# A change to a kernel

A Trainium2 kernel in raw Bass for eight cores. Each change is traced through the code before it is run; then its result is given, and at the end why.

## The inputs

From the reference program:

~~~python
D_MODEL = 1024
BATCH = 2
SEQ = 8192
DEPTH = 1
MEM_LEN = 256
EPS = 1e-6
LRU_WIDTH = 512
LRU_BLOCKS = 8
LRU_BLOCK = LRU_WIDTH // LRU_BLOCKS
CONV_WIDTH = 4
LRU_C = 8.0
MLA_HEADS = 8
QK_NOPE = 64
QK_ROPE = 32
QK_HEAD = QK_NOPE + QK_ROPE
V_DIM = 64
Q_LORA = 256
KV_LORA = 128
MLA_WIDTH = MLA_HEADS * V_DIM
ROPE_THETA = 10000.0
Q_BLOCK = 128
MIX_WIDTH = LRU_WIDTH + MLA_WIDTH
OFF_Y = LRU_WIDTH
OFF_CQ = 2 * LRU_WIDTH
OFF_CKV = OFF_CQ + Q_LORA
OFF_KR = OFF_CKV + KV_LORA
IN_COLS = OFF_KR + QK_ROPE
MEM_HEADS = 4
MEM_HEAD_DIM = 128
MEM_WIDTH = MEM_HEADS * MEM_HEAD_DIM
D_FF = 2816
FFN_CONV = 3
def setup_inputs(seed: int = 0) -> dict:
    key = jax.random.key(seed)
    ks = iter(jax.random.split(key, 40))
    f32 = jnp.float32
    def w(shape, fan_in):
        return jax.random.normal(next(ks), (DEPTH,) + shape, f32) * (fan_in ** -0.5)
    def gain(shape):
        return 1.0 + 0.05 * jax.random.normal(next(ks), (DEPTH,) + shape, f32)
    def bias(shape):
        return 0.01 * jax.random.normal(next(ks), (DEPTH,) + shape, f32)
    x = jax.random.normal(next(ks), (BATCH, SEQ, D_MODEL), f32)
    mem = jax.random.normal(next(ks), (BATCH, MEM_LEN, D_MODEL), f32)
    positions = jnp.broadcast_to(jnp.arange(SEQ, dtype=jnp.int32)[None, :], (BATCH, SEQ))
    u = jax.random.uniform(next(ks), (DEPTH, 2, LRU_WIDTH), f32, 0.9, 0.999)
    s = u ** (1.0 / LRU_C)
    lru_lambda = jnp.log(s) - jnp.log1p(-s)
    return {
        "x": x,
        "mem": mem,
        "positions": positions,
        "attn_norm": gain((D_MODEL,)),
        "w_in": w((D_MODEL, IN_COLS), D_MODEL),
        "lru_conv_w": w((2, CONV_WIDTH, LRU_WIDTH), CONV_WIDTH),
        "lru_conv_b": bias((2, LRU_WIDTH)),
        "lru_w_a": w((2, LRU_BLOCKS, LRU_BLOCK, LRU_BLOCK), LRU_BLOCK),
        "lru_b_a": bias((2, LRU_WIDTH)),
        "lru_w_i": w((2, LRU_BLOCKS, LRU_BLOCK, LRU_BLOCK), LRU_BLOCK),
        "lru_b_i": bias((2, LRU_WIDTH)),
        "lru_lambda": lru_lambda,
        "q_a_norm": gain((Q_LORA,)),
        "w_uq": w((Q_LORA, MLA_HEADS * QK_HEAD), Q_LORA),
        "kv_a_norm": gain((KV_LORA,)),
        "w_ukv": w((KV_LORA, MLA_HEADS * (QK_NOPE + V_DIM)), KV_LORA),
        "mla_q_norm": gain((QK_HEAD,)),
        "mla_k_norm": gain((QK_HEAD,)),
        "lru_out_norm": gain((LRU_WIDTH,)),
        "mla_out_norm": gain((MLA_WIDTH,)),
        "w_out": w((MIX_WIDTH, D_MODEL), MIX_WIDTH),
        "mem_attn_norm": gain((D_MODEL,)),
        "mem_norm": gain((D_MODEL,)),
        "w_mem_q": w((D_MODEL, MEM_WIDTH), D_MODEL),
        "w_mem_kv": w((D_MODEL, 2 * MEM_WIDTH), D_MODEL),
        "mem_q_norm": gain((MEM_HEAD_DIM,)),
        "mem_k_norm": gain((MEM_HEAD_DIM,)),
        "w_mem_o": w((MEM_WIDTH, D_MODEL), MEM_WIDTH),
        "ffn_norm": gain((D_MODEL,)),
        "w_up": w((D_MODEL, 2 * D_FF), D_MODEL),
        "ffn_conv_w": w((FFN_CONV, 2 * D_FF), FFN_CONV),
        "ffn_conv_b": bias((2 * D_FF,)),
        "w_down": w((D_FF, D_MODEL), D_FF),
    }
~~~

## The kernel

This version passes the check below. Parts that the changes do not touch are left out, as marked.

~~~python
import numpy as np
from contextlib import ExitStack
import concourse.bass as bass
import concourse.mybir as mybir
from concourse.bass_utils import run_bass_kernel_spmd
F32 = mybir.dt.float32
BF16 = mybir.dt.bfloat16
I32 = mybir.dt.int32
AF = mybir.ActivationFunctionType
ALU = mybir.AluOpType
EPS = 1e-6
D = 1024
DFF = 2816
MEM = 256
class Signal:
    def __init__(self, st, nc, name, known, seen):
        self.s = st.enter_context(nc.semaphore("s_" + name))
        self.n = 0
        self.known = known.get(name, {})
        self.seen = seen.setdefault(name, {})
    def tick(self, *name):
        self.n += 1
        self.seen[name] = self.n
        return 1
    def tick16(self, *name):
        self.n += 16
        self.seen[name] = self.n
        return 16
    def at(self, *name):
        return self.known[name] if self.known else 1
def ffn_windows(CH):
    nw = -(-CH // 510)
    if CH % 512 == 0 and CH >= 512:
        nw = max(nw, 1)
    base = CH // nw
    rem = CH - base * nw
    sizes = [base + (1 if i < rem else 0) for i in range(nw)]
    starts = [sum(sizes[:i]) for i in range(nw)]
    return list(zip(starts, sizes))
# ... lines 40 to 42 left out
    def add(name, n):
        nonlocal c
        o[name] = (c, n)
        c += n
# ... lines 47 to 71 left out
PPL = pp_layout()
def build(CH):
    known = {}
    _write(CH, {}, known)
    return _write(CH, known, {})
def _write(CH, known, seen):
    NB = CH // 512
    NKEY = 4 * CH
    NKT = NKEY // 128
    NKB = NKEY // 512
    NOWN = CH + 2
    NTL = CH // 128
    WINS = ffn_windows(CH)
    nc = bass.Bass("TRN2", target_bir_lowering=False)
    def din(name, shape, dt=F32):
        return nc.dram_tensor(name, list(shape), dt, kind="ExternalInput").ap()
# ... lines 88 to 106 left out
    out_d = nc.dram_tensor("out", [CH, D], F32, kind="ExternalOutput").ap()
    with ExitStack() as st:
        ASZ = 53200
        arena = st.enter_context(nc.sbuf_tensor("arena", [128, ASZ], F32))
        psum = st.enter_context(nc.psum_tensor("psum", [128, 8 * 512], F32))
        ps = [psum[:, 512 * i:512 * (i + 1)] for i in range(8)]
        def sig(name):
            return Signal(st, nc, name, known, seen)
        regs = [[0, ASZ]]
        def words(n):
            for r in regs:
                if r[1] - r[0] >= n:
                    r[0] += n
                    return r[0] - n
            raise AssertionError(("no room in SBUF", n, regs))
        def f32(n):
            o = words(n)
            return arena[:, o:o + n]
        def bf(n):
            m = (n + 1) // 2
            o = words(m)
            return arena[:, o:o + m].bitcast(BF16)[:, 0:n]
        PP = f32(PPL["_n"])
        def ppc(name, i=0, rows=slice(0, 128)):
            o = PPL[name][0]
            return PP[rows, o + i:o + i + 1]
        CONST = f32(8)
# ... lines 134 to 136 left out
        GKS = CONST[:, 3:4]
        GQS = CONST[:, 4:5]
        NEGH = f32(8)
        POSH = f32(8)
        IDF = f32(128)
        IDENT = bf(128)
        ONESB = bf(128)
        ONESF = f32(128)
        LP = f32(192)
        lam_o, flg_o, ba_o, bi_o = (PPL[n][0] for n in ("lam", "flg", "ba", "bi"))
        fwo, fbo = PPL["fw"][0], PPL["fb"][0]
        CAR = f32(64)
        nt_o = regs[0][0]
        GBC = f32(D)
        NT_X = [f32(D) for _ in range(2)]
        NT_J = bf(D)
        NT_H = [bf(D) for _ in range(2)]
        NT_S = [f32(2) for _ in range(2)]
        POSB = [f32(512) for _ in range(2)]
# ... lines 156 to 159 left out
        RST = [f32(512) for _ in range(2)]
        CKSQ = bf(1024)
        LO3 = [x.rearrange("p k t -> p (k t)").bitcast(F32).rearrange("p (c t) -> p c t", c=4) for x in X3]
        U = RST
        regs[:] = [[nt_end, ASZ]]
        ckvn_o = regs[0][0]
        CKVN = bf(NKEY)
        KT = [bf(NKEY)]
# ... lines 168 to 172 left out
        QSTASH = KT[0].bitcast(F32)
# ... lines 174 to 179 left out
        LRB = f32(-(-(CH + 1) // -(-(CH + 1) // 512)))
# ... lines 181 to 184 left out
        xro_o = regs[0][0]
# ... lines 186 to 189 left out
        RSO = f32(NOWN)
        KRB = f32(512)
        ck_o = regs[0][0]
        CK = [f32(512) for _ in range(2)]
        LOSQ3 = arena[:, ck_o:ck_o + 1024].bitcast(BF16).rearrange("p (c t) -> p c t", c=4)
        XH3 = bf(8 * 2).rearrange("p (k t) -> p k t", k=8)
        XHSQ3 = bf(8 * 2).rearrange("p (k t) -> p k t", k=8)
        HE3 = f32(8).rearrange("p (c t) -> p c t", c=4)
        HESQ3 = bf(8).rearrange("p (c t) -> p c t", c=4)
        xr_o = regs[0][0]
        XR3 = [f32(4 * 515).rearrange("p (c t) -> p c t", c=4) for _ in range(2)]
        regs[0][0] = xr_o
        HF3 = bf(4 * (CH + 1)).rearrange("p (c t) -> p c t", c=4)
        STGX3 = arena[:, xro_o:xro_o + 8 * 672].rearrange("p (k c) -> p k c", k=8)
        STGY3 = arena[:, lru_o:lru_o + 8 * 768].rearrange("p (k c) -> p k c", k=8)
        regs[:] = [[keep_end, ASZ]]
        KM3 = bf(4 * MEM).rearrange("p (h t) -> p h t", h=4)
        VM3 = bf(2 * 512).rearrange("p (t c) -> p t c", t=2)
        hole_o = regs[0][0]
        oc_o = regs[0][0]
        OC = f32(1024)
        RK = [f32(NKT) for _ in range(2)]
        PHS, PH, OCH, OCR, GQK = f32(2 * NKT), bf(2 * NKT), f32(2), f32(2), f32(1)
        SQH = bf(2)
        SST, RTOK = f32(NTL + 1), f32(NTL + 1)
        wq_o = pass1_end
# ... lines 216 to 218 left out
        WUKV = bf(1024)
# ... lines 220 to 222 left out
        TAB = f32(NOWN)
# ... lines 224 to 226 left out
        KSQ = bf(NKEY)
# ... lines 228 to 230 left out
        QT = []
# ... lines 232 to 236 left out
        PT = [NT_X[i // 2].bitcast(BF16)[:, 1024 * (i % 2):1024 * (i % 2 + 1)] for i in range(4)]
        RB = GBC
        QAF, QE1, QE2 = (b.bitcast(F32) for b in (NT_J, NT_H[0], NT_H[1]))
        QRB = POSB[0]
        QDG = POSB[1]
        RQ = f32(4)
        SQQ = bf(512)
        SQO = bf(1024)
        WMQ3 = bf(8 * 512).rearrange("p (k c) -> p k c", k=8)
        DQM = [bf(512) for _ in range(2)]
# ... lines 247 to 251 left out
        MEMX = [f32(D) for _ in range(2)]
        regs[:] = [[xro_o, vv0_o]]
        GBM = f32(D)
# ... lines 255 to 259 left out
        XT = [arena[:, o:o + D] for o in xr_at]
# ... lines 261 to 271 left out
        DRB = [f32(512) for _ in range(2)]
        DRD = [f32(512) for _ in range(2)]
# ... lines 274 to 278 left out
        DSQ = [SQO[:, 512 * i:512 * i + 512] for i in range(2)]
# ... lines 280 to 283 left out
        ROUNDS = [4, 4, 4, 4, 4, 2]
        GP = 4
        NR = len(ROUNDS)
# ... lines 287 to 294 left out
        ECG = [NT_X[0][:, 0:512], NT_X[0][:, 512:1024], GBC[:, 0:512]]
        ECU = [NT_X[1][:, 0:512], NT_X[1][:, 512:1024], GBC[:, 512:1024]]
# ... lines 297 to 299 left out
        pos_in = [sig("pos_in%d" % i) for i in range(1)]
        p_mm, p_out, p_act, stash, q_tab = (sig(n) for n in ("p_mm", "p_out", "p_act", "stash", "q_tab"))
        wg_in = [sig("wg_in%d" % i) for i in range(2)]
        consts, ident, lp_act, lp = (sig(n) for n in ("consts", "ident", "lp_act", "lp"))
        n_sum, n_var, n_rstd, n_hb, n_tr, n_ht = (sig(n) for n in ("n_sum", "n_var", "n_rstd", "n_hb", "n_tr", "n_ht"))
        mk_mm, mk_sq, mk_ss, mk_rb, mk_done, mv_mm, mv_done = (sig(n) for n in ("mk_mm", "mk_sq", "mk_ss", "mk_rb", "mk_done", "mv_mm", "mv_done"))
        wx_in, wy_in, xh_in, wx_pad, wx, wy = (sig(n) for n in ("wx_in", "wy_in", "xh_in", "wx_pad", "wx", "wy"))
        wx2 = sig("wx2")
        xt_ld = [sig("xt_ld%d" % i) for i in range(2)]
        xsq, pj_mm, pj_out, nrm_mm, nrm_ln, nrm_rb, kvsq, krt, krsq, ckvn, cqn = (
            sig(n) for n in ("xsq", "pj_mm", "pj_out", "nrm_mm", "nrm_ln", "nrm_rb", "kvsq", "krt", "krsq", "ckvn", "cqn"))
        rope, sine, rtab, kr_e, car, halo = (sig(n) for n in ("rope", "sine", "rtab", "kr_e", "car", "halo"))
        conv, xcb, g_mm, g_t, g_e, g_s, g_i, g_b, scan, hf_out, lo_w, lo_sq, mixl, gelu, tap0 = (
            sig(n) for n in ("conv", "xcb", "g_mm", "g_t", "g_e", "g_s", "g_i", "g_b", "scan", "hf_out", "lo_w", "lo_sq", "mixl", "gelu", "tap0"))
        b_init, wqa, kt_rope = (sig(n) for n in ("b_init", "wqa", "kt_rope"))
        qk, ex, pv, acc_out, o_rec, o_mul, side = (sig(n) for n in ("qk", "ex", "pv", "acc_out", "o_rec", "o_mul", "side"))
        bk_mm, bk_sq, bk_ss, rk, bv_mm, bq_mm, bq_w, bq_ss, bq_rb, bq_pow, bq_bc, hs_mm, hs_ex, ho_mm, ho_w = (
            sig(n) for n in ("bk_mm", "bk_sq", "bk_ss", "rk", "bv_mm", "bq_mm", "bq_w", "bq_ss", "bq_rb", "bq_pow", "bq_bc", "hs_mm", "hs_ex", "ho_mm", "ho_w"))
        on_sq, on_ss, on_g, rtok, rsum, tailr = (sig(n) for n in ("on_sq", "on_ss", "on_g", "rtok", "rsum", "tailr"))
        wol_in, wom_in, cl_mm, cm_mm, cm_add = (sig(n) for n in ("wol_in", "wom_in", "cl_mm", "cm_mm", "cm_add"))
        xt_in = [sig("xt_in%d" % i) for i in range(4)]
        gb2_in, gb3_in, wmq_in, wmo_in = (sig(n) for n in ("gb2_in", "gb3_in", "wmq_in", "wmo_in"))
        dq_mm, dq_sq, dq_ss, dq_rb, dq, ds_mm, ds_ex, do_mm, dd_mm, d_rec, d_om, dm_mm, d_add, hnt = (
            sig(n) for n in ("dq_mm", "dq_sq", "dq_ss", "dq_rb", "dq", "ds_mm", "ds_ex", "do_mm", "dd_mm", "d_rec", "d_om", "dm_mm", "d_add", "hnt"))
        r1, r2, h1, h2, t1_mm, t1_out, t3_mm, t3_out, t3h_out = (
            sig(n) for n in ("r1", "r2", "h1", "h2", "t1_mm", "t1_out", "t3_mm", "t3_out", "t3h_out"))
# ... lines 326 to 330 left out
        KB = K1 + NB + 1
        NS = 3 * NB
        nwo = -(-(CH + 1) // 512)
        wsz = [(CH + 1) // nwo + (1 if i < (CH + 1) % nwo else 0) for i in range(nwo)]
        wins = [("slot", w // NB, w % NB, 512) for w in range(NS)]
        wins += [("fwd", 3, sum(wsz[:i]), wsz[i]) for i in range(nwo)]
        wins += [("bwd", 4, CH - sum(wsz[:i + 1]), wsz[i]) for i in range(nwo)]
        NL = len(wins)
        W0 = [0, NB, 2 * NB, NS, NS + nwo, NL]
        def blk(k):
            if k < K1:
                return "p", k // NB, k % NB * 512, 512
            if k < KB - 1:
                return "y", 3, (NB - 1 - (k - K1)) * 512, 512
            return "h", 3, CH, 2
        def units(k):
            return [("x", 0), ("x", 1), ("x", 2), ("x", 3), ("kv", 0), ("kr", 0)] if k < K1 else [
                ("y", 0), ("y", 1), ("y", 2), ("y", 3), ("cq", 0), ("cq", 1)]
        def x_of(k):
            return XH3 if k == KB - 1 else X3[k % 2]
        def tap_src(w, ct, tp):
            kind, _, t0, n = wins[w]
            if kind == "slot":
                return XR3[w % 2][:, ct, tp:tp + n]
            o = t0 + tp if kind == "fwd" else t0 + 6 - tp
            return XRO3[:, ct, o:o + n]
        def rstd_of(k):
            kind, s, t0, n = blk(k)
            return RST[k % 2][:, 0:n] if kind == "p" and s < 3 else RSO[:, t0:t0 + n]
        def norms(i):
            if 0 <= i + 1 < K1:
                yield "kv", i + 1
            elif K1 <= i + 1 < KB:
                yield "cq", i + 1
            if 0 <= i + 3 < K1 or i + 3 == KB - 1:
                yield "ss", i + 3
            if 0 <= i - 1 < NL and wins[i - 1][0] == "bwd":
                yield "lo", i - 1
            if i == NL + 1:
                yield "lo", NL
        A_ITERS = range(-5, NL + 3)
# ... lines 372 to 379 left out
        NP = CH // 1024
        NT_ALL = 8 * NP * NKT
# ... lines 382 to 410 left out
        def halo_steps(h):
            for j in range(hparts(h)):
                yield ("hq", h, j)
            yield None
            yield ("hs", h)
            yield None
            yield ("hx", h)
            yield None
            for j in range(hparts(h)):
                yield ("hp", h, j)
            yield None
            yield ("ho", h)
        def hparts(h):
            return 8 if h else 4
# ... lines 425 to 447 left out
        def attention_steps():
            for h in range(8):
# ... lines 450 to 452 left out
                for p in range(NP):
                    for t in range(NKT):
                        i = (h * NP + p) * NKT + t
                        Q = i // NKT
# ... lines 457 to 476 left out
        def last_side():
            order = [(NTL, 0), (NTL, 1)] + [(ti, half) for ti in range(NTL) for half in range(2)]
            room = 2 * NKT * NP // 2
            steps = [None] * (NP * NKT)
            first = NKT // 4
            for n, (ti, half) in enumerate(order):
                steps[first + n * (NP * NKT - first - 2) // len(order)] = ("cl", 7, ti, half)
            return steps
# ... lines 485 to 508 left out
        NU = 4 + NTL
        def unit(u):
            return (None, u, 2) if u < 4 else ((u - 4) // 4, u % 4, 512)
        def tile(ti):
            return (CH, 2, None) if ti == NTL else (ti * 128, 128, ti // 4)
# ... lines 514 to 546 left out
        def side_ready(pe, step):
            if side_before[step]:
                pe.wait_ge(side.s, side.at(*side_before[step]))
            else:
                pe.wait_ge(p_out.s, p_out.at("qn", nqb - 1))
        c_tiles = [(i * 128, 128) for i in range(NTL)] + [(CH, 2)]
        HS = 8 * NP * NKT - NP * NKT
        NW = len(WINS)
        E_ALL = 22 * NW
        def e_last(r):
            return (R0[r] + ROUNDS[r]) * NW - 1
        def e_steps():
            for r in range(NR + 1):
                downs = [("dn", r - 1, ti, half) for ti in range(NTL) for half in range(2)] if r else []
                ups = ROUNDS[r] * NW if r < NR else 0
                done = 0
                for k in range(ups):
                    yield ("up", r, k // NW, k % NW, R0[r] * NW + k)
                    while done < len(downs) and done < max(0, k - 1) * len(downs) // (ups - 2):
                        yield downs[done]
                        done += 1
                yield from downs[done:]
        def end_of_stage(e, no):
            e.drain().then_inc(stage_end.s, 1)
            e.wait_ge(stage_end.s, 5 * no)
        def tr_bank(i):
            return ps[6 + i % 2]
        def norm_sum(act, i, x, n):
            if i:
                act.wait_ge(n_sum.s, n_sum.at(i - 1))
            act.activation(out=NT_J[0:n], in_=x, func=AF.Square, accum_out=NT_S[i % 2][0:n, 0:1]).then_inc(n_sum.s, n_sum.tick(i))
        def norm_var(dve, i, n):
            dve.wait_ge(n_sum.s, n_sum.at(i))
            dve.tensor_scalar(out=NT_S[i % 2][0:n, 1:2], in0=NT_S[i % 2][0:n, 0:1], scalar1=1.0 / D, scalar2=EPS, op0=ALU.mult,
                              op1=ALU.add).then_inc(n_var.s, n_var.tick(i))
        def norm_scale(dve, i, x, n, gb):
            rs = NT_S[i % 2][0:n, 1:2]
            dve.wait_ge(n_rstd.s, n_rstd.at(i))
            if i >= 2:
                dve.wait_ge(n_tr.s, n_tr.at(i - 2))
            dve.scalar_tensor_tensor(out=NT_H[i % 2][0:n], in0=x, scalar=rs, in1=gb[0:n], op0=ALU.mult,
                                     op1=ALU.mult).then_inc(n_hb.s, n_hb.tick(i))
        def norm_rstd(pool, i, n):
            rs = NT_S[i % 2][0:n, 1:2]
            pool.wait_ge(n_var.s, n_var.at(i))
            pool.tensor_tensor(out=rs, in0=rs, in1=NEGH[0:n, 0:1], op=ALU.pow).then_inc(n_rstd.s, n_rstd.tick(i))
        def norm_transpose(pe, i, n):
            pbf = tr_bank(i).bitcast(BF16)
            pe.wait_ge(n_hb.s, n_hb.at(i))
            for kc in range(8):
                ins = pe.transpose(pbf[:, kc * 128:kc * 128 + n], NT_H[i % 2][0:n, kc * 128:(kc + 1) * 128], IDENT[0:n, 0:n])
            ins.then_inc(n_tr.s, n_tr.tick(i))
        def tr_src(i, n):
            return tr_bank(i).bitcast(BF16).rearrange("p (k t) -> p k t", k=8)[:, :, 0:n]
        def sp_program(sp):
            sp.dma_start(out=PP, in_=pp_d).then_inc(pp_in.s, pp_in.tick16("pp"))
            sp.dma_start(out=STGX3[:, :, 0:512], in_=w_in[:, 0:512].rearrange("(k p) c -> p k c", p=128)).then_inc(wx_in.s, wx_in.tick16(0))
            sp.dma_start(out=STGX3[:, :, 512:672], in_=w_in[:, 1280:1440].rearrange("(k p) c -> p k c", p=128)).then_inc(wx_in.s, wx_in.tick16(1))
            sp.dma_start(out=STGY3, in_=w_in[:, 512:1280].rearrange("(k p) c -> p k c", p=128)).then_inc(wy_in.s, wy_in.tick16("w"))
            for s in range(4):
                if s >= 1:
                    sp.wait_ge(rope.s, rope.at("cast", s - 1))
                sp.dma_start(out=RP0.bitcast(I32), in_=posk[s]).then_inc(pos_in[0].s, pos_in[0].tick16("k", s))
            sp.wait_ge(pj_mm.s, pj_mm.at(KB - 1, 5))
            sp.wait_ge(g_mm.s, g_mm.at(W0[4] - 1, 3, 1))
            for mt in range(2):
                sp.dma_start(out=MEMX[mt], in_=mem_d[mt * 128:(mt + 1) * 128, :]).then_inc(x_in[mt].s, x_in[mt].tick16(mt))
            sp.wait_ge(conv.s, conv.at(NL - 1, 3, 0))
            sp.dma_start(out=GBM, in_=gvec[2, :].partition_broadcast(128)).then_inc(gbc_in.s, gbc_in.tick16("mem"))
            end_of_stage(sp, 1)
# ... lines 617 to 633 left out
        def pool_program(pool):
# ... lines 635 to 640 left out
            pool.memset(ONESB, 1.0)
            pool.memset(ONESF, 1.0).then_inc(consts.s, consts.tick("all"))
            pool_stage_a(pool)
            end_of_stage(pool, 1)
# ... lines 645 to 673 left out
        def up_weights(pool, j):
            for s in range(2):
                pool.dma_start(out=WUP4[j % 3][:, :, s, :], in_=w_up[:, s * DFF + j * 128:s * DFF + (j + 1) * 128].rearrange(
                    "(k p) c -> p k c", p=128)).then_inc(wu_in[j % 3].s, wu_in[j % 3].tick16(j, s))
        def pool_stage_a(pool):
            def gates_in(k):
                if k >= 2:
                    pool.wait_ge(g_mm.s, g_mm.at(W0[k - 1] - 1, 3, 1))
                pool.dma_start(out=WGL4[k % 2][:, :, 0, :], in_=wa_d[k].rearrange("c i o -> i c o")).then_inc(
                    wg_in[k % 2].s, wg_in[k % 2].tick16(k, 0))
                pool.dma_start(out=WGL4[k % 2][:, :, 1, :], in_=wi_d[k].rearrange("c i o -> i c o")).then_inc(
                    wg_in[k % 2].s, wg_in[k % 2].tick16(k, 1))
            pool.memset(WX3[:, :, 640:704], 0.0).then_inc(wx_pad.s, wx_pad.tick("zero"))
            pool.memset(CAR, 0.0).then_inc(consts.s, consts.tick("A"))
            for i in A_ITERS:
                w = i + 1
                if 0 <= w < NL:
                    n = wins[w][3]
                    kind, kw, t0, _ = wins[w]
                    if w == 0:
                        pool.wait_ge(wy.s, wy.at("all"))
                    if kind == "slot":
                        pool.wait_ge(pj_out.s, pj_out.at(w, 3))
                    elif kind == "fwd":
                        pool.wait_ge(pj_out.s, pj_out.at(NS + min(NB - 1, (t0 + n - 1) // 512), 3))
                        if t0 == 0:
                            pool.wait_ge(halo.s, halo.at(NS))
                    cwo = PPL["cw"][0] + kw * 16
                    for ct in range(4):
                        if i >= 0:
                            pool.wait_ge(g_i.s, g_i.at(i, ct))
                        pool.tensor_scalar(out=XC3[:, ct, 0:n], in0=tap_src(w, ct, 3), scalar1=PP[:, cwo + ct * 4 + 3:cwo + ct * 4 + 4],
                                           scalar2=ppc("cb", 4 * kw + ct), op0=ALU.mult, op1=ALU.add).then_inc(tap0.s, tap0.tick(w, ct))
                    for ct in range(4):
                        if w >= 1:
                            pool.wait_ge(g_mm.s, g_mm.at(w - 1, ct, 1))
                        pool.wait_ge(conv.s, conv.at(w, ct, 0))
                        pool.tensor_copy(out=XCB3[:, ct, 0:n], in_=XC3[:, ct, 0:n]).then_inc(xcb.s, xcb.tick(w, ct))
                k = i + 4
                if 0 <= k < KB - 1:
                    _, s, t0, n = blk(k)
                    if k >= 2:
                        pool.wait_ge(pj_mm.s, pj_mm.at(k - 2, 5))
                    pool.dma_start(out=X3[k % 2], in_=xt[s, :, t0:t0 + n].rearrange("(k p) t -> p k t", p=128)).then_inc(
                        xt_ld[k % 2].s, xt_ld[k % 2].tick16(k))
                if i == -4:
                    for s in range(2):
                        gates_in(s)
                    pool.dma_start(out=XH3, in_=xht.rearrange("(k p) t -> p k t", p=128)).then_inc(xh_in.s, xh_in.tick16("x"))
                for s in range(2, 5):
                    if i == W0[s - 1] + 1:
                        gates_in(s)
                j = i - (K1 - NB - 2)
                if 0 <= j < NB:
                    pool.wait_ge(q_tab.s, q_tab.at("c"))
                    pool.wait_ge(xcb.s, xcb.at(w, 3))
                    for o, y in ((60, RP1), (62, RP2)):
                        if j == 0:
# ... lines 732 to 736 left out
                if i == KB - 2:
                    pool.wait_ge(pj_mm.s, pj_mm.at(KB - 1, 5))
                    for c2 in range(2):
                        pool.dma_start(out=WQA4[:, c2, :, 0:96], in_=w_uq[c2 * 128:(c2 + 1) * 128, :].rearrange("p (h c) -> p h c", h=8)).then_inc(
                            wuq_in.s, wuq_in.tick16(c2))
                    pool.dma_start(out=WUKV, in_=w_ukv).then_inc(wukv_in.s, wukv_in.tick16("w"))
                if i == NL - 1:
                    pool.wait_ge(conv.s, conv.at(NL - 1, 3, 0))
                    pool.dma_start(out=WMKV3, in_=w_mkv.rearrange("(k p) c -> p k c", p=128)).then_inc(wmkv_in.s, wmkv_in.tick16("w"))
                    pool.wait_ge(xcb.s, xcb.at(NL - 1, 3))
                    for row, o, e in ((96, 0, 60), (64, CH, 62)):
                        pool.tensor_copy(out=TAB[row:row + 32, 0:CH], in_=QSTASH[32:64, o:o + CH])
                        pool.tensor_copy(out=TAB[row:row + 32, CH:CH + 2], in_=CAR[32:64, e:e + 2]).then_inc(stash.s, stash.tick("tab", row))
                        pool.wait_ge(stash.s, stash.at("tab", row))
                if 0 <= i < NL and wins[i][0] == "fwd":
                    _, _, t0, n = wins[i]
                    pool.wait_ge(scan.s, scan.at(i, 3))
                    pool.tensor_copy(out=HF3[:, :, t0:t0 + n], in_=TI3[:, :, 0:n]).then_inc(hf_out.s, hf_out.tick(i))
        def own_part(w):
            t0 = wins[w][2]
            return (1, 0) if t0 < 0 else (0, t0)
        def pe_program(pe):
            pe_stage_a(pe)
            end_of_stage(pe, 1)
            pe_head0(pe)
            pe_stage_b(pe)
            pe_stage_d(pe)
            end_of_stage(pe, 2)
            pe_stage_e(pe)
        def pe_stage_a(pe):
            def proj(k, us):
                n = blk(k)[3]
                w3 = WX3 if k < K1 else WY3
                for u in us:
                    g = 6 * k + u
                    if g >= 2:
                        pe.wait_ge(pj_out.s, pj_out.at((g - 2) // 6, (g - 2) % 6))
                    for kc in range(8):
                        ins = pe.matmul(ps[g % 2][:, 0:n], lhsT=w3[:, kc, u * 128:(u + 1) * 128], rhs=x_of(k)[:, kc, :],
                                        start=(kc == 0), stop=(kc == 7))
                    ins.then_inc(pj_mm.s, pj_mm.tick(k, u))
            def gates(w, cts):
                _, k, _, n = wins[w]
                if w == W0[k] and cts[0] == 0:
                    pe.wait_ge(wg_in[k % 2].s, wg_in[k % 2].at(k, 1))
                for ct in cts:
                    if ct >= 2:
                        pe.wait_ge(g_t.s, g_t.at(w, ct - 2, 1))
                    elif w >= 1:
                        pe.wait_ge(g_t.s, g_t.at(w - 1, ct + 2, 1))
                    pe.wait_ge(xcb.s, xcb.at(w, ct))
                    for gate in range(2):
                        pe.matmul(ps[4 + 2 * (ct % 2) + gate][:, 0:n], lhsT=WGL4[k % 2][:, ct, gate, :], rhs=XCB3[:, ct, 0:n],
                                  start=True, stop=True).then_inc(g_mm.s, g_mm.tick(w, ct, gate))
            for i in A_ITERS:
                if 0 <= i < NL:
                    gates(i, (2, 3))
                if 0 <= i + 2 < KB:
                    proj(i + 2, range(2, 6))
                for u in norms(i):
                    what, k = u
                    b = nrm_no[u]
                    if b >= 2:
                        pe.wait_ge(nrm_ln.s, nrm_ln.at(*nrm_key[b - 2]))
                    bank = ps[2 + b % 2]
                    if what == "kv":
                        pe.wait_ge(kvsq.s, kvsq.at(k))
                        ins = pe.matmul(bank, lhsT=ONESB[:, 0:128], rhs=CKSQ[:, 0:512], start=True, stop=True)
                    elif what == "cq":
                        n = blk(k)[3]
                        pe.wait_ge(kvsq.s, kvsq.at(k, 1))
                        for c2 in range(2):
# ... lines 809 to 815 left out
                    else:
                        pe.wait_ge(lo_sq.s, lo_sq.at(k))
                        lo, n, sq = (0, 2, HESQ3) if k == NL else (own_part(k)[0], wins[k][3], LOSQ3)
                        for ct in range(4):
                            ins = pe.matmul(bank[:, lo:n], lhsT=ONESB[:, 0:128], rhs=sq[:, ct, lo:n], start=(ct == 0), stop=(ct == 3))
                    ins.then_inc(nrm_mm.s, nrm_mm.tick(*u))
                if 0 <= i + 3 < KB:
                    if i + 3 == 0:
                        pe.wait_ge(wx.s, wx.at("all"))
                        pe.wait_ge(wx2.s, wx2.at("all"))
                    if i + 3 == K1:
                        pe.wait_ge(wy.s, wy.at("all"))
                    if i + 3 < KB - 1:
                        pe.wait_ge(xt_ld[(i + 3) % 2].s, xt_ld[(i + 3) % 2].at(i + 3))
# ... lines 830 to 832 left out
        def pe_head0(pe):
            def bank_free(step):
                before = pre_before[step]
                if before:
                    what, n = before
                    done = p_act if what == "v" else p_out
                    pe.wait_ge(done.s, done.at("qb" if what == "q" else what, n))
            pe.wait_ge(ident.s, ident.at("id"))
            pe.wait_ge(wukv_in.s, wukv_in.at("w"))
            for step in pre_list:
# ... lines 843 to 914 left out
        def pe_stage_b(pe):
            for step in attention_steps():
# ... lines 917 to 991 left out
                elif what == "hq":
# ... lines 993 to 997 left out
                    HB = NKT // hparts(h)
# ... lines 999 to 1003 left out
                elif what == "hp":
# ... lines 1005 to 1007 left out
                    HB = NKT // hparts(h)
# ... lines 1009 to 1157 left out
        def dn_no(r, ti, half):
            return (r * NTL + ti) * 2 + half
        def dn_key(gd):
            return gd // (2 * NTL), (gd // 2) % NTL, gd % 2
# ... lines 1162 to 1174 left out
        def rstd_from(act, out, sums, dim, eps, done, key):
            act.activation(out=out, in_=sums, func=AF.Ln, scale=1.0 / dim, bias=eps).then_inc(done.s, done.tick(*key, "ln"))
            act.wait_ge(done.s, done.at(*key, "ln"))
            act.activation(out=out, in_=out, func=AF.Exp, scale=-0.5).then_inc(done.s, done.tick(*key))
        def lcol(o, k, ct):
            return LP[:, o + 4 * k + ct:o + 4 * k + ct + 1]
        def act_stage_a(act):
            def gate_branch(k, cts):
                if K1 <= k < KB:
                    _, _, t0, n = blk(k)
                    for ct in cts:
                        act.wait_ge(pj_out.s, pj_out.at(k, ct))
                        act.activation(out=GG3[:, ct, t0:t0 + n], in_=U[ct % 2][:, 0:n], func=AF.Gelu_apprx_tanh).then_inc(gelu.s, gelu.tick(k, ct))
# ... lines 1188 to 1380 left out
            def row_root(src, rows, rs, done, ti):
                act.activation(out=NT_J[0:rows], in_=src, func=AF.Square, accum_out=rs[0:rows, 0:1]).then_inc(done.s, done.tick(ti, "sum"))
                act.wait_ge(done.s, done.at(ti, "sum"))
                act.activation(out=rs[0:rows, 1:2], in_=rs[0:rows, 0:1], func=AF.Ln, scale=1.0 / D, bias=CONST[0:rows, 0:1]).then_inc(
                    done.s, done.tick(ti, "ln"))
                act.wait_ge(done.s, done.at(ti, "ln"))
                act.activation(out=rs[0:rows, 1:2], in_=rs[0:rows, 1:2], func=AF.Exp, scale=-0.5).then_inc(done.s, done.tick(ti))
            def token_root(what, rows, cols):
                act.activation(out=RTOK[rows, cols], in_=SST[rows, cols], func=AF.Ln, scale=1.0 / 512, bias=CONST[rows, 0:1]).then_inc(
                    rtok.s, rtok.tick(what, "ln"))
                act.wait_ge(rtok.s, rtok.at(what, "ln"))
                act.activation(out=RTOK[rows, cols], in_=RTOK[rows, cols], func=AF.Exp, scale=-0.5).then_inc(rtok.s, rtok.tick(what))
# ... lines 1393 to 1466 left out
        def act_stage_e(act):
            def silu(it):
                act.wait_ge(up_c.s, up_c.at(2 * it, 2))
                c_ = ECG[it % 3]
                n = WINS[it % NW][1]
                act.activation(out=c_[:, 0:n], in_=c_[:, 0:n], func=AF.Silu).then_inc(up_sg.s, up_sg.tick(it))
            for step in e_steps():
# ... lines 1474 to 1477 left out
                for s, c_ in enumerate((ECG[it % 3], ECU[it % 3])):
# ... lines 1479 to 1482 left out
                    act.activation(out=c_[:, 0:n], in_=ps[(2 * it + s) % 5][:, 1:n + 1], func=AF.Identity, scale=PP[:, fwo + 3 * chn + 1:fwo + 3 * chn + 2],
                                   bias=PP[:, fbo + chn:fbo + chn + 1]).then_inc(up_c0.s, up_c0.tick(it, s))
                if it:
                    silu(it - 1)
            silu(E_ALL - 1)
        def dve_program(dve):
            dve.wait_ge(consts.s, consts.at("all"))
            dve.wait_ge(pp_in.s, pp_in.at("pp"))
            dve.tensor_scalar(out=IDENT, in0=IDF, scalar1=0.0, scalar2=None, op0=ALU.is_equal).then_inc(ident.s, ident.tick("id"))
            dve.wait_ge(ident.s, ident.at("id"))
            dve.tensor_scalar(out=IDF, in0=IDF, scalar1=0.0, scalar2=None, op0=ALU.is_equal).then_inc(ident.s, ident.tick("f32"))
            dve.wait_ge(lp_act.s, lp_act.at("ln"))
            dve.tensor_scalar(out=LP[:, 20:40], in0=LP[:, 0:20], scalar1=-4.0, scalar2=None, op0=ALU.mult).then_inc(lp.s, lp.tick("half"))
# ... lines 1496 to 1498 left out
            dve.tensor_scalar(out=LP[:, 60:80], in0=PP[:, ba_o:ba_o + 20], scalar1=0.5, scalar2=None, op0=ALU.mult)
            dve.tensor_scalar(out=LP[:, 80:100], in0=PP[:, bi_o:bi_o + 20], scalar1=0.5, scalar2=None, op0=ALU.mult).then_inc(lp.s, lp.tick("all"))
            dve_stage_a(dve)
            end_of_stage(dve, 1)
# ... lines 1503 to 1507 left out
        def dve_stage_a(dve):
            def fl(k, i):
                return PP[:, flg_o + 4 * k + i:flg_o + 4 * k + i + 1]
            def nfl(k, i):
                return LP[:, 40 + 4 * k + i:40 + 4 * k + i + 1]
            def step(ins, *key):
                ins.then_inc(car.s, car.tick(*key))
                dve.wait_ge(car.s, car.at(*key))
            def keep(k, what, lo, hi, last):
                for o, u in ((lo, 2), (hi, 3)):
                    w = 4 if what == "state" else 12
                    c = CAR[:, o:o + w] if what == "state" else CAR[:, o:o + w].rearrange("p (c t) -> p c t", c=4)
                    step(dve.tensor_scalar(out=c, in0=c, scalar1=nfl(k, u), scalar2=None, op0=ALU.mult), k, what, "k", u)
                    step(dve.scalar_tensor_tensor(out=c, in0=last, scalar=fl(k, u), in1=c, op0=ALU.mult, op1=ALU.add), k, what, "u", u)
            def pick(k, what, lo, hi, to):
                w = 4 if what == "state" else 12
                step(dve.tensor_scalar(out=CAR[:, to:to + w], in0=CAR[:, lo:lo + w], scalar1=fl(k, 0), scalar2=None, op0=ALU.mult), k, what, "p")
                step(dve.scalar_tensor_tensor(out=CAR[:, to:to + w], in0=CAR[:, hi:hi + w], scalar=fl(k, 1), in1=CAR[:, to:to + w], op0=ALU.mult,
                                              op1=ALU.add), k, what, "q")
# ... lines 1527 to 1538 left out
            for kc in range(4):
                for to, of, n in ((0, 0, 640), (704, 640, 32), (736, 656, 16), (752, 640, 16)):
                    ins = dve.tensor_scalar(out=WX3[:, kc, to:to + n], in0=STGX3[:, kc, of:of + n], scalar1=ppc("gat", kc), scalar2=None, op0=ALU.mult)
            ins.then_inc(wx.s, wx.tick("all"))
            def evac(k, u):
                kind, s, t0, n = blk(k)
# ... lines 1545 to 1547 left out
                if what == "x":
                    out = XR3[k % 2][:, c, 3:515] if s < 3 else XRO3[:, c, 3 + t0:3 + t0 + n]
                    dve.tensor_tensor(out=out, in0=pb, in1=rstd_of(k), op=ALU.mult).then_inc(pj_out.s, pj_out.tick(k, u))
                elif what == "kv":
                    dve.tensor_tensor(out=CK[k % 2], in0=pb, in1=rstd_of(k), op=ALU.mult).then_inc(pj_out.s, pj_out.tick(k, u))
                elif what == "kr":
                    r, j = slice(64, 128), t0 // 512
                    key0 = s * CH + t0
                    if k >= 1:
                        dve.wait_ge(krsq.s, krsq.at(k - 1))
                    dve.tensor_tensor(out=T1[r], in0=pb[r, :], in1=rstd_of(k)[r], op=ALU.mult).then_inc(pj_out.s, pj_out.tick(k, u))
                    dve.wait_ge(pj_out.s, pj_out.at(k, u))
                    dve.tensor_copy(out=TABK[64:96], in_=FC[32 * j:32 * j + 32, 0:512]).then_inc(krt.s, krt.tick(k))
                    dve.tensor_copy(out=TABK[96:128], in_=FS[32 * j:32 * j + 32, 0:512]).then_inc(rtab.s, rtab.tick(k, "tab"))
# ... lines 1562 to 1564 left out
                elif what == "y":
                    if c >= 2:
                        dve.wait_ge(gelu.s, gelu.at(k, c - 2))
                    elif k > K1:
                        dve.wait_ge(gelu.s, gelu.at(k - 1, c + 2))
                    dve.tensor_tensor(out=U[c % 2][:, 0:n], in0=pb[:, 0:n], in1=rstd_of(k), op=ALU.mult).then_inc(pj_out.s, pj_out.tick(k, u))
                else:
                    dve.tensor_tensor(out=CQ3[k % 2][:, c, 0:n], in0=pb[:, 0:n], in1=rstd_of(k), op=ALU.mult).then_inc(pj_out.s, pj_out.tick(k, u))
            def taps(w, ct):
                kind, kw, t0, n = wins[w]
                cwo = PPL["cw"][0] + (kw * 4 + ct) * 4
                out = XC3[:, ct, 0:n]
                for tp in (2, 1, 0):
                    cw = PP[:, cwo + tp:cwo + tp + 1]
                    if tp == 2:
                        dve.wait_ge(tap0.s, tap0.at(w, ct))
                    else:
                        dve.wait_ge(conv.s, conv.at(w, ct, tp + 1))
                    ins = dve.scalar_tensor_tensor(out=out, in0=tap_src(w, ct, tp), scalar=cw, in1=out, op0=ALU.mult, op1=ALU.add)
                    ins.then_inc(conv.s, conv.tick(w, ct, tp))
            for i in A_ITERS:
                w = i - 2
                if (0 <= w < NL and wins[w][0] == "bwd") or w == NL:
                    lo, t0 = own_part(w) if w < NL else (0, CH)
                    n = wins[w][3] if w < NL else 2
                    src = LO3[w % 2] if w < NL else HE3
                    dve.wait_ge(nrm_rb.s, nrm_rb.at("lo", w))
                    for ct in range(4):
                        dve.scalar_tensor_tensor(out=MIXL3[:, ct, t0:t0 + n - lo], in0=src[:, ct, lo:n], scalar=ppc("glru", ct), in1=LRB[:, lo:n],
                                                 op0=ALU.mult, op1=ALU.mult).then_inc(mixl.s, mixl.tick(w, ct))
                if w == NL:
                    break
# ... lines 1597 to 1618 left out
                if 0 <= k < K1:
                    _, s, t0, _ = blk(k)
                    if 2 <= k:
                        dve.wait_ge(conv.s, conv.at(k - 2, 3, 0))
                    if s < 3 and t0:
                        dve.wait_ge(pj_out.s, pj_out.at(k - 1, 3))
                        dve.tensor_copy(out=XR3[k % 2][:, :, 0:3], in_=XR3[(k - 1) % 2][:, :, 512:515]).then_inc(halo.s, halo.tick(k))
                    elif t0 == 0:
                        if s:
                            dve.wait_ge(pj_out.s, pj_out.at(k - 1, 3))
                            keep(s - 1, "halo", 8, 20, XR3[(k - 1) % 2][:, :, 512:515])
                        if s < 3:
# ... lines 1631 to 1646 left out
                if 0 <= i < NL:
                    n = wins[i][3]
                    for ct in range(4):
                        dve.wait_ge(g_t.s, g_t.at(i, ct, 1))
                        dve.scalar_tensor_tensor(out=TI3[:, ct, 0:n], in0=TI3[:, ct, 0:n], scalar=1.0, in1=XC3[:, ct, 0:n], op0=ALU.add,
                                                 op1=ALU.mult).then_inc(g_i.s, g_i.tick(i, ct))
                w = i + 1
                for ct in range(4):
                    if 0 <= k < KB:
                        evac(k, 2 + ct)
                    if 0 <= w < NL:
                        kind, _, t0, n = wins[w]
                        if ct == 0:
                            if kind == "slot":
                                dve.wait_ge(halo.s, halo.at(w))
                                dve.wait_ge(pj_out.s, pj_out.at(w, 3))
                            elif kind == "fwd":
                                dve.wait_ge(pj_out.s, pj_out.at(NS + min(NB - 1, (t0 + n - 1) // 512), 3))
                            if w == 0:
                                dve.wait_ge(wy.s, wy.at("all"))
                        if i >= 0:
                            dve.wait_ge(g_i.s, g_i.at(i, ct))
                        taps(w, ct)
                if late_rope is not None:
                    slot_angles(dve, late_rope)
                if 0 <= i < NL:
# ... lines 1673 to 1681 left out
                    for ct in range(4):
                        dve.wait_ge(g_i.s, g_i.at(i, ct))
                        dve.wait_ge(g_s.s, g_s.at(i, ct))
                        dve.tensor_tensor(out=TI3[:, ct, 0:n], in0=TI3[:, ct, 0:n], in1=A23[:, ct, 0:n], op=ALU.mult).then_inc(g_b.s, g_b.tick(i, ct))
                    for ct in range(4):
                        dve.wait_ge(g_b.s, g_b.at(i, ct))
# ... lines 1688 to 1721 left out
            dve.tensor_scalar(out=FC, in0=FS, scalar1=0.25, scalar2=None, op0=ALU.add).then_inc(rope.s, rope.tick("add", s))
# ... lines 1723 to 1791 left out
        def dve_stage_b(dve):
            r = slice(64, 96)
            for step in attention_steps():
                what, h = step[0], step[1]
                kt, qt = KT[h % 2], QT[h % 2]
                if what == "out":
                    Q = step[2]
# ... lines 1799 to 1806 left out
                elif what == "mul":
                    Q = step[2]
# ... lines 1809 to 1892 left out
                elif what == "sq":
                    Q = step[2]
# ... lines 1895 to 1897 left out
                elif what == "ssq":
                    Q = step[2]
# ... lines 1900 to 1916 left out
        def squares(dve, c, Q):
            on = ON3[:, c, Q % NP * 1024:Q % NP * 1024 + 1024]
            dve.wait_ge(o_mul.s, o_mul.at(Q))
            dve.tensor_tensor(out=SQO, in0=on, in1=on, op=ALU.mult).then_inc(on_sq.s, on_sq.tick(Q))
            dve.wait_ge(on_sq.s, on_sq.at(Q))
            dve.tensor_scalar(out=on, in0=on, scalar1=ppc("gmla", c), scalar2=None, op0=ALU.mult).then_inc(on_g.s, on_g.tick(Q))
        def token_sums(dve, c, Q, bank, done, key):
            p0 = Q % NP * 8
            dve.wait_ge(on_ss.s, on_ss.at(Q))
            if c == 0:
                dve.tensor_copy(out=SST[:, p0:p0 + 8], in_=bank[:, 0:8]).then_inc(done.s, done.tick(*key))
            else:
                dve.wait_ge(side.s, side.at("ssq", 2 * c - 1, Q - 2 * NP))
                dve.tensor_tensor(out=SST[:, p0:p0 + 8], in0=SST[:, p0:p0 + 8], in1=bank[:, 0:8], op=ALU.add).then_inc(done.s, done.tick(*key))
        def dve_stage_d(dve):
            lastQ = 8 * NP - 1
            def scaled(ti, rs, root, out, gb, ready):
                rows = tile(ti)[1]
                dve.wait_ge(root.s, root.at(ti))
                dve.scalar_tensor_tensor(out=out[0:rows], in0=XT[ti][0:rows], scalar=rs[0:rows, 1:2], in1=gb[0:rows], op0=ALU.mult,
                                         op1=ALU.mult).then_inc(ready.s, ready.tick(ti))
# ... lines 1938 to 2016 left out
            def gate(r, jj, w, it):
                t0, n = WINS[w]
                dve.wait_ge(up_sg.s, up_sg.at(it))
                dve.wait_ge(up_c.s, up_c.at(2 * it + 1, 2))
                if r >= 2 and w == 0 and jj == 0:
                    dve.wait_ge(dn_mm.s, dn_mm.at(r - 2, NTL - 1, 1))
                dve.tensor_tensor(out=ACTT3[r % 2][:, jj, t0:t0 + n], in0=ECG[it % 3][:, 0:n], in1=ECU[it % 3][:, 0:n], op=ALU.mult).then_inc(
                    up_act.s, up_act.tick(it))
# ... lines 2025 to 2055 left out
            def _(sp):
                sp_program(sp)
            @block.gpsimd
            def _(pool):
                pool_program(pool)
            @block.tensor
            def _(pe):
                pe_program(pe)
            @block.scalar
            def _(act):
                act_program(act)
            @block.vector
            def _(dve):
                dve_program(dve)
    return nc
def _cols(v, rows=128):
    v = np.asarray(v, np.float32)
    return np.ascontiguousarray(v.reshape(-1, rows).T)
def prep_core(inp, b, c, CH):
# ... lines 2075 to 2101 left out
    def put(name, arr):
        o, n = PPL[name]
        arr = np.asarray(arr, f32)
        if arr.ndim == 1:
            arr = np.broadcast_to(arr[None, :], (128, arr.shape[0]))
        assert arr.shape[1] == n, (name, arr.shape, n)
        pp[:arr.shape[0], o:o + n] = arr
    put("flg", flg.reshape(-1))
    put("msk", msk)
    cw = np.zeros((128, 5, 4, 4), f32)
# ... lines 2112 to 2124 left out
        for ct in range(4):
# ... lines 2126 to 2133 left out
    def rotperm(g):
        g = np.asarray(g, f32)
        r = g.copy()
        r[64:80] = g[80:96]
        r[80:96] = g[64:80]
        return r
# ... lines 2140 to 2145 left out
    put("gqc", np.tile(gq[64:96], 4)[:, None]); put("gqs", np.tile(rotperm(gq)[64:96], 4)[:, None])
    put("gat", _cols(inp["attn_norm"][0]))
    put("gkc", np.tile(gk[64:96], 4)[:, None]); put("gks", np.tile(rotperm(gk)[64:96], 4)[:, None])
# ... lines 2149 to 2173 left out
_NC_CACHE = {}
def kernel(**inputs):
    inputs = {k: np.asarray(v) for k, v in inputs.items()}
    B, SEQ, _ = inputs["x"].shape
    CH = SEQ // 4
# ... lines 2179 to 2189 left out
~~~

## The check

Each version is built for the chip and then run in the instruction-level simulator with its race detector on. The run must end, and the outputs must be finite and agree with the reference within bounds. A version can fail by a data race, a semaphore race, a deadlock, NaN or inf, wrong values, a read of memory that it has not written, or a refusal by the build. The simulator fills memory that was never written with NaN and refuses most reads of bytes that still belong to an earlier tile.

## Change 1, to the kernel above

~~~diff
--- before.py
+++ after.py
@@ -200,6 +200,7 @@
         XR3 = [f32(4 * 515).rearrange("p (c t) -> p c t", c=4) for _ in range(2)]
         regs[0][0] = xr_o
         HF3 = bf(4 * (CH + 1)).rearrange("p (c t) -> p c t", c=4)
+        DG = arena[:, xro_o:xro_o + 3 * 12 * 128].rearrange("p (k c t o) -> p k c t o", k=3, c=4, t=3)
         STGX3 = arena[:, xro_o:xro_o + 8 * 672].rearrange("p (k c) -> p k c", k=8)
         STGY3 = arena[:, lru_o:lru_o + 8 * 768].rearrange("p (k c) -> p k c", k=8)
         regs[:] = [[keep_end, ASZ]]
@@ -309,8 +310,8 @@
         xsq, pj_mm, pj_out, nrm_mm, nrm_ln, nrm_rb, kvsq, krt, krsq, ckvn, cqn = (
             sig(n) for n in ("xsq", "pj_mm", "pj_out", "nrm_mm", "nrm_ln", "nrm_rb", "kvsq", "krt", "krsq", "ckvn", "cqn"))
         rope, sine, rtab, kr_e, car, halo = (sig(n) for n in ("rope", "sine", "rtab", "kr_e", "car", "halo"))
-        conv, xcb, g_mm, g_t, g_e, g_s, g_i, g_b, scan, hf_out, lo_w, lo_sq, mixl, gelu, tap0 = (
-            sig(n) for n in ("conv", "xcb", "g_mm", "g_t", "g_e", "g_s", "g_i", "g_b", "scan", "hf_out", "lo_w", "lo_sq", "mixl", "gelu", "tap0"))
+        conv, xcb, g_mm, g_t, g_e, g_s, g_i, g_b, scan, hf_out, lo_w, lo_sq, mixl, gelu, tap0, dg, cv_mm = (
+            sig(n) for n in ("conv", "xcb", "g_mm", "g_t", "g_e", "g_s", "g_i", "g_b", "scan", "hf_out", "lo_w", "lo_sq", "mixl", "gelu", "tap0", "dg", "cv_mm"))
         b_init, wqa, kt_rope = (sig(n) for n in ("b_init", "wqa", "kt_rope"))
         qk, ex, pv, acc_out, o_rec, o_mul, side = (sig(n) for n in ("qk", "ex", "pv", "acc_out", "o_rec", "o_mul", "side"))
         bk_mm, bk_sq, bk_ss, rk, bv_mm, bq_mm, bq_w, bq_ss, bq_rb, bq_pow, bq_bc, hs_mm, hs_ex, ho_mm, ho_w = (
@@ -346,6 +347,8 @@
         def units(k):
             return [("x", 0), ("x", 1), ("x", 2), ("x", 3), ("kv", 0), ("kr", 0)] if k < K1 else [
                 ("y", 0), ("y", 1), ("y", 2), ("y", 3), ("cq", 0), ("cq", 1)]
+        def on_pe(w):
+            return 0 <= w < NS - 1
         def x_of(k):
             return XH3 if k == KB - 1 else X3[k % 2]
         def tap_src(w, ct, tp):
@@ -709,6 +712,16 @@
                             pool.wait_ge(g_mm.s, g_mm.at(w - 1, ct, 1))
                         pool.wait_ge(conv.s, conv.at(w, ct, 0))
                         pool.tensor_copy(out=XCB3[:, ct, 0:n], in_=XC3[:, ct, 0:n]).then_inc(xcb.s, xcb.tick(w, ct))
+                if i in (-3, 1, 5):
+                    s = (i + 3) // 4
+                    pool.wait_ge(ident.s, ident.at("f32"))
+                    pool.wait_ge(wx.s, wx.at("all"))
+                    pool.wait_ge(wx2.s, wx2.at("all"))
+                    for ct in range(4):
+                        for tp in range(3):
+                            cwo = PPL["cw"][0] + (s * 4 + ct) * 4 + tp
+                            ins = pool.tensor_scalar(out=DG[:, s, ct, tp, :], in0=IDF, scalar1=PP[:, cwo:cwo + 1], scalar2=None, op0=ALU.mult)
+                    ins.then_inc(dg.s, dg.tick(s))
                 k = i + 4
                 if 0 <= k < KB - 1:
                     _, s, t0, n = blk(k)
@@ -780,6 +793,8 @@
                 if w == W0[k] and cts[0] == 0:
                     pe.wait_ge(wg_in[k % 2].s, wg_in[k % 2].at(k, 1))
                 for ct in cts:
+                    if ct < 2 and on_pe(w):
+                        pe.wait_ge(conv.s, conv.at(w, 2 * ct + 1, 0))
                     if ct >= 2:
                         pe.wait_ge(g_t.s, g_t.at(w, ct - 2, 1))
                     elif w >= 1:
@@ -788,11 +803,26 @@
                     for gate in range(2):
                         pe.matmul(ps[4 + 2 * (ct % 2) + gate][:, 0:n], lhsT=WGL4[k % 2][:, ct, gate, :], rhs=XCB3[:, ct, 0:n],
                                   start=True, stop=True).then_inc(g_mm.s, g_mm.tick(w, ct, gate))
+            def convolve(w, ct):
+                kw = wins[w][1]
+                if ct == 0:
+                    if w == W0[kw]:
+                        pe.wait_ge(dg.s, dg.at(kw))
+                    pe.wait_ge(halo.s, halo.at(w))
+                    pe.wait_ge(pj_out.s, pj_out.at(w, 3))
+                if w >= 1:
+                    pe.wait_ge(g_t.s, g_t.at(w - 1, 2 + ct // 2, 1))
+                for tp in range(3):
+                    ins = pe.matmul(ps[4 + ct], lhsT=DG[:, kw, ct, tp, :], rhs=tap_src(w, ct, tp), start=(tp == 0), stop=(tp == 2))
+                ins.then_inc(cv_mm.s, cv_mm.tick(w, ct))
             for i in A_ITERS:
                 if 0 <= i < NL:
                     gates(i, (2, 3))
-                if 0 <= i + 2 < KB:
-                    proj(i + 2, range(2, 6))
+                for ct in range(4):
+                    if 0 <= i + 2 < KB:
+                        proj(i + 2, [2 + ct])
+                    if on_pe(i + 1):
+                        convolve(i + 1, ct)
                 for u in norms(i):
                     what, k = u
                     b = nrm_no[u]
@@ -1574,6 +1604,11 @@
                 kind, kw, t0, n = wins[w]
                 cwo = PPL["cw"][0] + (kw * 4 + ct) * 4
                 out = XC3[:, ct, 0:n]
+                if on_pe(w):
+                    dve.wait_ge(tap0.s, tap0.at(w, ct))
+                    dve.wait_ge(cv_mm.s, cv_mm.at(w, ct))
+                    dve.tensor_tensor(out=out, in0=out, in1=ps[4 + ct], op=ALU.add).then_inc(conv.s, conv.tick(w, ct, 0))
+                    return
                 for tp in (2, 1, 0):
                     cw = PP[:, cwo + tp:cwo + tp + 1]
                     if tp == 2:
~~~

### Trace

1. Hunks in order.
 - `DG` is added: a view of the arena at `xro_o`, 3·12·128 = 4608 words, with indices (k, c, t, o).
 - Signals `dg` and `cv_mm` are added.
 - `on_pe(w)` is added, true for 0 <= w < NS-1.
 - Pool stage A at i = -3, 1, 5 fills `DG[:, s]` from `IDF` and PP, and ticks `dg`.
 - `gates` gets a wait on `conv` for ct < 2.
 - `convolve` on PE puts three fp32 matmuls into `ps[4 + ct]` and ticks `cv_mm`. The projections of units 2..5 are interleaved with it.
 - DVE `taps` becomes one add from `ps[4+ct]` for such windows, ticking `conv` (w,ct,0).

2. Numbers. SEQ 8192 gives CH = 2048, NB = 4, NS = 12, W0 = [0, 4, 8, 12, ...]. `on_pe` covers windows 0..10, all slots with n = 512 and kw = w // 4 in 0..2. Pool's `s = (i + 3) // 4` gives 0, 1, 2 at i = -3, 1, 5, so all 36 blocks of DG are written.

3. Values. DG[p,o] = IDF[p,o]·cw[p]. IDF has become 0/1 by the tick `ident` "f32", which Pool waits for. The matmul gives out[o,t] = cw[o]·src[o,t], summed over tp 0..2. Pool's tap0 has already put tap 3 plus the bias into XC3. The column `(s*4+ct)*4+tp` equals the one in the old `taps`, and Pool's `kw * 16 + ct*4 + 3` agrees with it. The arithmetic is equivalent, all in fp32.

4. Legality. Both matmul operands are fp32 in SBUF, and the output is 512 fp32 columns, exactly one bank. The Trainium skill's PSUM page limits a matmul output to one bank, and this meets it. The DVE add has one PSUM input and one SBUF input, and its shapes are 512 and 512. Pool touches only SBUF. Two more semaphores join roughly 135 printed ones plus a few hidden lines; 256 exist on the core, of which some are reserved.

5. Does DG overwrite staged weights that are still being read? DG's 4608 words lie inside STGX3's 5376. Pool waits for `wx` "all" and `wx2` "all". `wx` ticks on DVE's last scaling for kc 0..3. The `wx2` tick is in left-out lines, but PE already takes the same pair as "WX3 complete", so the scaling reads are behind it. PP is covered too: DVE waited `pp_in` before `wx`. STGX3 and STGY3 are loaded by DMAs that nothing orders, so they are disjoint, and DG cannot hit STGY3.

6. Does XRO3 overwrite DG too soon? XRO3's allocation is left out; its name `xro_o` and the staging there suggest that it starts at DG's base. Its first projected write is evac(12, c), behind `pj_mm` of block 12. PE reaches proj(12) no earlier than the end of i = 9, after convolve(10, 3) in the same iteration. Matmuls complete in program order, so the last DG read is done. Own-chunk halo writes come behind `conv.at(k - 2, 3, 0)` = conv(10,3,0) at k = 12, itself behind cv_mm(10,3). Window 11 stays on DVE, which is why the limit is NS-1. This closes.

7. XR3 reuse. evac(k) writes XR3[k%2], which window k-2 read. DVE has by then issued taps(k-2, 3), hence waited `cv_mm.at(k-2, 3)`; the Pool read is covered by `tap0`. PE's own reads wait `halo` (w) and `pj_out` (w,3), the pair that DVE used before.

8. Banks 4..7, last trip's gates against the new convolution. gates(w-1,2) uses 4 and 5, gates(w-1,3) uses 6 and 7. convolve(w,0) and (w,1) wait g_t(w-1,2,1); ct 2 and 3 wait g_t(w-1,3,1), through `2 + ct // 2`. Each bank is therefore drained by ACT before PE writes it. For w = 0 nothing precedes.

9. Convolution against the following gates. gates(w,0) overwrites banks 4 and 5, which DVE reads for ct 0 and 1: the wait is conv(w,1,0). gates(w,1) overwrites 6 and 7: the wait is conv(w,3,0). gates(w,2) and (w,3) then wait g_t(w,0,1) and g_t(w,1,1). A DVE read of bank 4 while PE fills bank 5 is on different banks. Each accumulation group starts with `start=(tp == 0)` in its own bank, with no other group open there.

10. Deadlock question: PE now waits for g_t(i,2,1) and g_t(i,3,1) in mid-iteration. In the old code, proj(i+2,4) waits pj_out(i+2,2), and DVE issues that evac after its loop of `g_t.at(i, ct, 1)` for all four ct. PE therefore already waited transitively for g_t(i,3,1) before proj(i+2,4), ahead of where convolve(i+1,2) now stands. Only convolve(i+1,0) and (i+1,1) move the g_t(i,2,1) wait before proj(i+2,3). That product reaches others only through evac(i+2,3), which itself comes after all the g_t(i) waits, so no cycle.

11. DVE against PE order. DVE does evac(i+2,2), taps(i+1,0), evac(i+2,3), taps(i+1,1), and so on; PE does proj(i+2,2), convolve(i+1,0), proj(i+2,3), convolve(i+1,1). proj(i+2,5) needs pj_out(i+2,3), after taps(i+1,0), whose cv_mm was issued long before. gates(i+1,1) at the end of the iteration waits conv(i+1,3,0), after evac(i+2,5); proj(i+2,5) is earlier on PE. That evac also waits krsq(i+1), work on the previous block; its issuing lines are left out.

12. Pool order. At i = -3 it waits only for `ident`, `wx` and `wx2`. Their visible Pool needs, `consts` and `wx_pad`, precede the loop; block 0's load was issued at i = -4. dg(0) = 1 is needed by PE at i = -1. dg(1) = 2 comes after window 2's work at i = 1 and is needed for window 4 at PE i = 3; window 2 uses DG[0]. dg(2) = 3 comes at i = 5 and is needed for window 8 at PE i = 7. No cycle.

13. Counters. `conv` now ticks once per (w,ct) for w <= 10. Every printed wait for those windows uses the key (w,ct,0), and values come from the recorded first pass. `dg` has Pool alone as incrementer, `cv_mm` PE alone.

14. Weighing: no fault appears. The riskiest new access is DG under XRO3, closed by `return 0 <= w < NS - 1` together with PE order before proj(12). Some doubt remains over the left-out ACT and allocation lines. The forecast is a pass.

Verdict before the run: it passes the check (chance of passing: 85 in 100).

### Result

The version passed the check. It also gave the right result on a Trainium2 chip.

## Why change 1 passed

A near version deadlocked:

~~~text
DeadlockException: Deadlock detected!
simulate(): machine quiescent with 5 timeline(s) still parked — deadlock:
  Core 0: PE waits for DVE, DVE waits for PE.
  Core 0: PE is stuck at I-1009 (EventSemaphore, just before kernel.py:788): s_pj_out (Sem144) is 9 and must be >= 10. DVE I-22852 (TensorTensor, kernel.py:1579) would add 1, but comes 3 instructions after I-22849, where DVE is stuck; 116 more instructions would add to it.
  Core 0: DVE is stuck at I-22849 (EventSemaphore, just before kernel.py:1609): s_cv_mm (Sem175) is 0 and must be >= 1. PE I-1023 (Matmult, kernel.py:816) would add 1, but comes 14 instructions after I-1009, where PE is stuck; 43 more instructions would add to it.
[cut]
~~~

From that version to this one:

~~~diff
--- before.py
+++ after.py
@@ -804,23 +804,24 @@
                         pe.matmul(ps[4 + 2 * (ct % 2) + gate][:, 0:n], lhsT=WGL4[k % 2][:, ct, gate, :], rhs=XCB3[:, ct, 0:n],
                                   start=True, stop=True).then_inc(g_mm.s, g_mm.tick(w, ct, gate))
-            def convolve(w):
+            def convolve(w, ct):
                 kw = wins[w][1]
-                if w == W0[kw]:
-                    pe.wait_ge(dg.s, dg.at(kw))
-                pe.wait_ge(halo.s, halo.at(w))
-                pe.wait_ge(pj_out.s, pj_out.at(w, 3))
-                for ct in range(4):
-                    if w >= 1:
-                        pe.wait_ge(g_t.s, g_t.at(w - 1, 2 + ct // 2, 1))
-                    for tp in range(3):
-                        ins = pe.matmul(ps[4 + ct], lhsT=DG[:, kw, ct, tp, :], rhs=tap_src(w, ct, tp), start=(tp == 0), stop=(tp == 2))
-                    ins.then_inc(cv_mm.s, cv_mm.tick(w, ct))
+                if ct == 0:
+                    if w == W0[kw]:
+                        pe.wait_ge(dg.s, dg.at(kw))
+                    pe.wait_ge(halo.s, halo.at(w))
+                    pe.wait_ge(pj_out.s, pj_out.at(w, 3))
+                if w >= 1:
+                    pe.wait_ge(g_t.s, g_t.at(w - 1, 2 + ct // 2, 1))
+                for tp in range(3):
+                    ins = pe.matmul(ps[4 + ct], lhsT=DG[:, kw, ct, tp, :], rhs=tap_src(w, ct, tp), start=(tp == 0), stop=(tp == 2))
+                ins.then_inc(cv_mm.s, cv_mm.tick(w, ct))
             for i in A_ITERS:
                 if 0 <= i < NL:
                     gates(i, (2, 3))
-                if 0 <= i + 2 < KB:
-                    proj(i + 2, range(2, 6))
-                if on_pe(i + 1):
-                    convolve(i + 1)
+                for ct in range(4):
+                    if 0 <= i + 2 < KB:
+                        proj(i + 2, [2 + ct])
+                    if on_pe(i + 1):
+                        convolve(i + 1, ct)
                 for u in norms(i):
                     what, k = u
~~~

The change could most easily have broken on the order of projections and convolutions on PE. `proj(k, [5])` waits for `pj_out` (k,3), because two projection banks alternate. DVE adds that only in `evac(k, 3)`, which it reaches after `taps(w, 0)`, and `taps` now waits for `cv_mm` (w,0).

The near version ran `proj(i + 2, range(2, 6))` whole, then `convolve(i + 1)`. At i = -1, k = 1 and w = 0. Block 0 gives six `pj_out` ticks and units 0 to 2 of block 1 give three more: the message's 9. PE needs 10, from unit 3. DVE is parked with `cv_mm` at 0. PE's missing step is 14 instructions ahead: eight matmuls of unit 5, the three waits on `dg`, `halo` and `pj_out`, and three convolution matmuls. The 43 further adders make 44, which is 11 windows of four.

In the passing version `proj(i + 2, [2 + ct])` alternates with `convolve(i + 1, ct)`. `convolve(w, 0)` through `convolve(w, 2)` stand before unit 5, so `taps(w, 0)` can finish and `evac(k, 3)` follow. The rule, that no engine may wait for work whose producer waits for a later instruction in its own queue, comes from the code and the message.

The trace in hindsight. Step 11 decided it: unit 5 needs "pj_out(i+2,3), after taps(i+1,0)", whose `cv_mm` already stands earlier on PE.

Step 10 has one false clause: "Only convolve(i+1,0) and (i+1,1) move the g_t(i,2,1) wait before proj(i+2,3)". `convolve(i+1, 1)` comes after `proj(i+2, [3])`; only `convolve(i+1, 0)` precedes it. The conclusion of no cycle stands.

Step 6 inferred the place of `XRO3` from its name. Step 11 placed the first gates at the iteration's end, and steps 8 and 9 took ACT's reads of the gate banks, from left-out lines. The pass settles those doubts for this version in the simulator, and the chip run gave the right result.

To carry over. When work moves from one in-order engine to another that already hands results back to it, write both instruction orders side by side and check that each wait's producer does not itself wait for something later in the waiter's queue.
